# A change to a kernel

A Trainium2 kernel in raw Bass for eight cores. Each change is traced through the code before it is run; then its result is given, and at the end why.

## The inputs

From the reference program:

~~~python
D_MODEL = 1024
BATCH = 8
SEQ = 2048
DEPTH = 4
N_MIXERS = 2
N_A = (DEPTH + 1) // 2
N_B = DEPTH // 2
CONV_WIDTH = 31
POOL_WINDOWS = (2, 4, 8, 16)
N_POOL_GROUPS = len(POOL_WINDOWS)
POOL_GROUP = D_MODEL // N_POOL_GROUPS
D_FF = int(math.ceil(8 * D_MODEL / 3 / 256) * 256)
DN_ALPHA = float((2 * DEPTH) ** 0.25)
DN_BETA = float((8 * DEPTH) ** -0.25)
LN_EPS = 1e-5
kernel_name = "hybrid_conformer_conv_multiscale_pool_deepnorm"
def setup_inputs(seed: int = 0) -> dict:
    key = jax.random.key(seed)
    ks = jax.random.split(key, 24)
    f32 = jnp.float32
    D, C = D_MODEL, POOL_GROUP
    nrm = lambda k, shape, s: (jax.random.normal(k, shape, f32) * s).astype(f32)
    return {
        "x": nrm(ks[0], (BATCH, SEQ, D), 1.0),
        "a_w_in": nrm(ks[1], (N_A, D, 2 * D), D ** -0.5),
        "a_b_in": nrm(ks[2], (N_A, 2 * D), 0.01),
        "a_w_dw": nrm(ks[3], (N_A, CONV_WIDTH, 1, D), CONV_WIDTH ** -0.5),
        "a_b_dw": nrm(ks[4], (N_A, D), 0.01),
        "a_ln_g": 1.0 + nrm(ks[5], (N_A, D), 0.01),
        "a_ln_b": nrm(ks[6], (N_A, D), 0.01),
        "a_w_out": nrm(ks[7], (N_A, D, D), DN_BETA * D ** -0.5),
        "a_b_out": nrm(ks[8], (N_A, D), 0.01),
        "p_w": nrm(ks[9], (N_B, N_POOL_GROUPS, C, C), DN_BETA * C ** -0.5),
        "p_b": nrm(ks[10], (N_B, N_POOL_GROUPS, C), 0.01),
        "p_scale": 1.0 + nrm(ks[11], (N_B, D), 0.01),
        "ffn_w_gate": nrm(ks[12], (DEPTH, D, D_FF), D ** -0.5),
        "ffn_w_up": nrm(ks[13], (DEPTH, D, D_FF), D ** -0.5),
        "ffn_w_down": nrm(ks[14], (DEPTH, D_FF, D), DN_BETA * D_FF ** -0.5),
        "ln1_g": 1.0 + nrm(ks[15], (DEPTH, D), 0.01),
        "ln1_b": nrm(ks[16], (DEPTH, D), 0.01),
        "ln2_g": 1.0 + nrm(ks[17], (DEPTH, D), 0.01),
        "ln2_b": nrm(ks[18], (DEPTH, D), 0.01),
    }
~~~

## The kernel

This version passes the check below. Parts that the changes do not touch are left out, as marked.

~~~python
import contextlib
import numpy as np
import concourse.bass as bass
import concourse.mybir as mybir
from concourse.bass_utils import run_bass_kernel_spmd
F32 = mybir.dt.float32
BF16 = mybir.dt.bfloat16
AF = mybir.ActivationFunctionType
ALU = mybir.AluOpType
D = 1024
SEQ = 2048
NB = 8
DEPTH = 4
DFF = 2816
NJ = DFF // 128
HJ = NJ // 2
KW = 31
ALPHA = float((2 * DEPTH) ** 0.25)
EPS = 1e-5
POOL_W = (2, 4, 8, 16)
NS = 2 * DEPTH
NGU, NWD, NMR, NX8, NDD = 4, 3, 2, 3, 3
XG = 528
XR = 3 * XG + 524
C_ONE, C_PAR, C_MASK = 0, 128, 256
C_LN = C_MASK + 16
C_BO = C_LN + 128
C_BIN = C_BO + 16
C_CV = C_BIN + 32
C_PL = C_CV + 96
C_INV = C_PL + 32
NC = C_INV + 64
def is_conv(i):
    return (i // 2) % 2 == 0
def norm_slots(N, kind):
    out = [[("sum", N), ("mean", N), ("var", N), ("rstd", N), ("sub", N, 0), ("sub", N, 1)],
           [("sub", N, 2), ("sub", N, 3), ("mlt", N, 0), ("mlt", N, 1)],
           [(kind, N, 0), (kind, N, 1), ("mlt", N, 2), ("mlt", N, 3), ("sub", N, 4), ("sub", N, 5)],
           [(kind, N, 2), (kind, N, 3), ("sub", N, 6), ("sub", N, 7), ("mlt", N, 4), ("mlt", N, 5)],
           [("mlt", N, 6), ("mlt", N, 7)] + [(kind, N, c) for c in range(4, 8)]]
    return out
def ip(i, c):
    at = 3 if i == 1 else 1
    first = {0: [("w8", i, 0)] if i != 1 else [], at: [("xl", i, 0, 0), ("xl", i, 0, 1)], at + 1: [("xl", i, 1, 0)]}
    return [("ipg", i, c), ("ipv", i, c), ("glu", i, c)] + first.get(c, [])
def cv(i, c):
    nxt = [("w8", i, c + 1)] if c < 7 else [("w8", 1, 0)] if i == 0 else []
    nxt += [("xl", i, c + 1, 1)] * (c < 7) + [("xl", i, c + 2, 0)] * (c < 6)
    return [("cv", i, c)] + nxt + [("sqr", ("cl", i), c), ("acc", ("cl", i), c)]
def out_proj(i, d):
    N = ("n1", i)
    return [("out", i, d), ("sqr", N, d)] + ([("acc", N, d - 1)] if d else []) + ([("acc", N, 7)] if d == 7 else [])
def put(slots, first, parts):
    for q, part in enumerate(parts):
        slots[first + q] += part
def stage_slots(s):
    slots = []
    for h in range(2):
        slots += [[("gu", s, h * HJ + j)] for j in range(HJ)]
        if h == 1 and s == NS - 1:
            break
        for d in range(8):
            slots.append([("dn", s, h, d)])
            if h == 1:
                slots[-1] += [("sqr", ("n2", s), d)] + ([("acc", ("n2", s), d - 1)] if d else [])
    if s < NS - 1:
        slots[-1].append(("acc", ("n2", s), 7))
    i = s + 1
    if s:
        N = ("n2", s - 1)
        if s < NS - 1 and is_conv(i):
            put(slots, 0, norm_slots(N, "fin"))
            put(slots, 5, [[("fx", N, c) for c in range(4)], [("fx", N, c) for c in range(4, 8)]])
        else:
            put(slots, 0, norm_slots(N, "fx"))
    if s == NS - 1:
        return slots
    if s == 0:
        put(slots, 0, [cv(1, 0)[-2:] + cv(1, 1)[-2:] + cv(1, 2)] + [cv(1, c) for c in range(3, 8)])
        put(slots, 1, [[("xp", 1, 2 * q), ("xp", 1, 2 * q + 1)] for q in range(4)])
        put(slots, 7, norm_slots(("cl", 1), "fin"))
        first = 13
    elif is_conv(i):
        put(slots, 5, [ip(i, c) for c in range(8)])
        put(slots, 8, [cv(i, c) for c in range(8)])
        put(slots, 16, norm_slots(("cl", i), "fin"))
        first = 21
    else:
        parts = [("ph", i)] * (i % 2 == 0) + [("pl", i, g, part) for g in range(4) for part in range(g + 2)]
        put(slots, 5, [parts[2 * q:2 * q + 2] for q in range(8)])
        put(slots, 9, [[("pm", i, d)] for d in range(8)])
        put(slots, 13, [[("sqr", ("n1", i), d), ("acc", ("n1", i), d)] for d in range(8)])
        first = None
    if first is not None:
        put(slots, first, [out_proj(i, 2 * q) + out_proj(i, 2 * q + 1) for q in range(4)])
        put(slots, first + 4, norm_slots(("n1", i), "fin"))
    else:
        put(slots, 21, norm_slots(("n1", i), "fin"))
    return slots
def start_steps():
    out = [("cast", 0, c) for c in range(8)]
    for c in range(8):
        out += ip(0, c) + (cv(0, c - 2) if c > 1 else []) + [("xp", 0, c)]
        if 1 <= c <= 4:
            out += [("ldx", 2 * c - 2), ("ldx", 2 * c - 1)]
        if c >= 4:
            out += [("cast", 1, 2 * c - 8), ("cast", 1, 2 * c - 7)]
    out += ip(1, 0) + cv(0, 6) + ip(1, 1) + cv(0, 7)
    def some(kind, N, cs):
        return [(kind, N, c) for c in cs]
    def done(N, cs):
        return [x for c in cs for x in (("mlt", N, c), ("fin", N, c))]
    N = ("cl", 0)
    out += ip(1, 2)[:1] + [("sum", N), ("mean", N), ("var", N), ("rstd", N)] + some("sub", N, range(4)) + ip(1, 2)[1:]
    out += done(N, range(3)) + some("sub", N, (4,)) + ip(1, 3) + done(N, (3, 4)) + some("sub", N, (5, 6)) + ip(1, 4)
    out += done(N, (5, 6)) + some("sub", N, (7,)) + done(N, (7,)) + ip(1, 5)
    for d in range(8):
        out += out_proj(0, d)
    N = ("n1", 0)
    out += ip(1, 6)[:1] + [("sum", N), ("mean", N), ("var", N), ("rstd", N)] + some("sub", N, range(2)) + ip(1, 6)[1:]
    out += some("sub", N, (2,)) + done(N, range(2)) + some("sub", N, (3,)) + ip(1, 7) + cv(1, 0)[:-2]
    out += done(N, (2, 3)) + some("sub", N, range(4, 6)) + cv(1, 1)[:-2] + some("sub", N, (6, 7))
    out += some("mlt", N, range(4, 8)) + some("fin", N, range(4, 8))
    return out
def end_steps():
    out = []
    parts = [[] for _ in range(8)]
    for n in range(2):
        N = ("n2", NS - 1, n)
        for q in range(4):
            out += [("dq", n, q)]
            for d in (2 * q, 2 * q + 1):
                out += [("sqr", N, d)] + ([("acc", N, d - 1)] if d else [])
            out += ([("acc", N, 7)] if q == 3 else []) + parts[q]
        parts = norm_slots(N, "fx")
        parts = [parts[0], parts[1], parts[2], parts[3] + parts[4]]
    return out + [x for part in parts for x in part]
ORDER = start_steps() + [x for s in range(NS) for slot in stage_slots(s) for x in slot] + end_steps()
UNIT = {}
for _s in ORDER:
    if _s[0] == "gu":
        _names = [("gate",) + _s[1:], ("up",) + _s[1:]]
    elif _s[0] == "sum":
        _names = [("sumS", _s[1]), ("sumQ", _s[1])]
    elif _s[0] in ("dn", "dq", "ipg", "ipv", "cv", "out", "pm"):
        _names = [_s]
    else:
        _names = []
    for _n in _names:
        UNIT[_n] = len(UNIT)
def incs(step):
    kind = step[0]
    if kind in ("cast", "glu", "w8", "sub"):
        return {"v_" + kind: 1}
    if kind == "sqr":
        return {"a_sq": 1}
    if kind == "acc":
        return {"v_s": 1, "v_q": 1} if step[2] else {}
    if kind == "var":
        return {"v_t": 1}
    if kind == "rstd":
        return {"a_ln": 1, "a_rs": 1}
    if kind == "mlt":
        return {"v_mul": 1}
    if kind == "fin":
        return {"a_st": 1} if step[1][0] == "cl" else {"a_xb": 1}
    if kind in ("fx", "xp"):
        return {"a_x": 1}
    if kind == "ph":
        return {"v_pl": 1}
    if kind == "pl":
        g, part = step[2], step[3]
        if part == 0:
            return {"v_pl": 5}
        return {"v_pl": 4 if part == g + 1 and step[1] % 2 == 0 else 1}
    if kind == "pm":
        return {"v_pz": 1}
    return {}
AT = {}
_run = {}
for _s in ORDER:
    for _n, _i in incs(_s).items():
        _run[_n] = _run.get(_n, 0) + _i
        AT[_n, _s] = _run[_n]
MR = {}
MR_END = {}
X8I = {}
X8_CV = {}
DDI = {}
DDV = {}
for _s in ORDER:
    if _s[0] == "ipg" and _s[1] > 1 or _s[0] == "out" and _s[2] % 2 == 0 or _s[0] == "pm" and _s[2] == 0:
        MR_END[len(MR)] = {"ipg": ("ipv",) + _s[1:], "out": ("out", _s[1], _s[2] + 1), "pm": ("pm", _s[1], 7)}[_s[0]]
        MR[_s] = len(MR)
    if _s[0] == "xl":
        X8_CV[len(X8I)] = ("cv", _s[1], _s[2])
# ... lines 197 to 201 left out
GLUS = [_s for _s in ORDER if _s[0] == "glu"]
W8S = [_s for _s in ORDER if _s[0] == "w8"]
PMS = [_s for _s in ORDER if _s[0] == "pm"]
CLS = [_s[1] for _s in ORDER if _s[0] == "sum" and _s[1][0] == "cl"]
def pair(N):
    return N[1] % 2
def norm_row(N):
    return 2 * (N[1] // 2) + (0 if N[0] == "n1" else 1)
def out_of(i):
    return ("out", i, 7) if is_conv(i) else ("pm", i, 7)
def build():
    nc = bass.Bass("TRN2", target_bir_lowering=False, dynamic_dma_scratch_size=8192)
    CL, PL = (0, 2), (1, 3)
    def dram(name, shape, kind="ExternalInput"):
        return nc.dram_tensor(name, list(shape), F32, kind=kind).ap()
# ... lines 217 to 225 left out
    ud = nc.dram_tensor("ud", [2, 2, 8, 2, 16, 8, XG], BF16, kind="Internal")
    es = contextlib.ExitStack()
    with es:
        def sb(name, shape, dt=F32):
            return es.enter_context(nc.sbuf_tensor("sb_" + name, list(shape), dt))
        def sem(name):
            return es.enter_context(nc.semaphore("s_" + name))
        x = [sb(f"x{p}", [128, 8, 1024]) for p in range(2)]
        xb = [sb(f"xb{p}", [128, 8, 1024], BF16) for p in range(2)]
        h = sb("h", [128, HJ, 1024], BF16)
        gu = sb("gu", [128, NGU, 2048], BF16)
        wd = sb("wd", [128, NWD, HJ * 128], BF16)
        mr = sb("mr", [128, NMR, 2048], BF16)
# ... lines 239 to 251 left out
        hb = sb("hb", [128, 2, 8])
        sbp = sb("sbp", [128, 2, 8])
        ps = es.enter_context(nc.psum_tensor("ps", [128, 8, 512], F32))
        ones = cst[:, C_ONE:C_ONE + 128]
        par = cst[:, C_PAR:C_PAR + 128]
        mask = cst[:, C_MASK:C_MASK + 16]
        lnc = cst[:, C_LN:C_LN + 128].rearrange("p (n a c) -> p n a c", n=8, a=2)
        bo = cst[:, C_BO:C_BO + 16].rearrange("p (l c) -> p l c", l=2)
        bin_ = cst[:, C_BIN:C_BIN + 32].rearrange("p (l a c) -> p l a c", l=2, a=2)
        cvc = cst[:, C_CV:C_CV + 96].rearrange("p (l a c) -> p l a c", l=2, a=3)
        plc = cst[:, C_PL:C_PL + 32].rearrange("p (l a c) -> p l a c", l=2, a=2)
        inv = cst[:, C_INV:C_INV + 64].rearrange("p (g h c) -> p g h c", g=4, h=2)
        zz = sg[:].bitcast(BF16)[:, 0:256]
        w8f = w8[:].bitcast(F32).rearrange("p a b c -> p (a b c)")
        xh = w8f[:, 0:128].rearrange("p (c h n) -> p c h n", c=8, h=2)
        fx8 = w8f[:, 128:160].rearrange("p (c h n) -> p c h n", c=2, h=2)
        st = co[:].bitcast(BF16).rearrange("p a b -> p (a b)").rearrange("p (c n) -> p c n", c=8)
        xbf = [xb[p][:].bitcast(F32).rearrange("p a b -> p (a b)") for p in range(2)]
        ta = x8[:].bitcast(F32).rearrange("p a b c -> p (a b c)")[:, 0:2080].rearrange("p (c h n) -> p c h n", c=2, h=2)
        tb = [xbf[p][:, 0:2080].rearrange("p (c h n) -> p c h n", c=2, h=2) for p in range(2)]
        d_c, d_tab, d_z = sem("d_c"), sem("d_tab"), sem("d_z")
        d_x = [[sem(f"d_x{p}{c}") for c in range(8)] for p in range(2)]
        d_win = [sem(f"d_win{c}") for c in range(8)]
        d_gu = [sem(f"d_gu{n}") for n in range(NGU)]
        d_wd = [sem(f"d_wd{n}") for n in range(NWD)]
        d_mr = [sem(f"d_mr{n}") for n in range(NMR)]
        d_wt = [sem(f"d_wt{d}") for d in range(8)]
        d_dd = [sem(f"d_dd{n}") for n in range(NDD)]
        d_x8 = [sem(f"d_x8{n}") for n in range(NX8)]
        d_y = sem("d_y")
        full = [sem(f"full{n}") for n in range(4)]
        free = [sem(f"free{n}") for n in range(4)]
        v_z, v_k, v_cast, v_glu, v_w8, v_s, v_q, v_t, v_sub, v_mul, v_pl, v_pz = (
            sem(n) for n in ("v_z", "v_k", "v_cast", "v_glu", "v_w8", "v_s", "v_q", "v_t", "v_sub", "v_mul", "v_pl", "v_pz"))
        a_sq, a_ln, a_rs, a_st, a_xb, a_x = (sem(n) for n in ("a_sq", "a_ln", "a_rs", "a_st", "a_xb", "a_x"))
        NK = 4
        def bank(unit, n):
            return ps[:, 2 * (UNIT[unit] % 4) + n, :]
        def both(unit):
            b = 2 * (UNIT[unit] % 4)
            return ps[:, b:b + 2, :].rearrange("p a n -> p (a n)")
        def filled(unit):
            return full[UNIT[unit] % 4], UNIT[unit] // 4 + 1
        def emptied(unit):
            return free[UNIT[unit] % 4], UNIT[unit] // 4 + 1
        wdf = wd[:].rearrange("p a n -> p (a n)")
        def win_home(i, c):
            if i > 1:
                return mr[:, MR["ipg", i, c] % NMR, :]
            return mr[:, c, :] if c < 2 else gu[:, c - 2, :] if c < 6 else wdf[:, (c - 6) * 2048:(c - 5) * 2048]
        def ud_rows(i, c):
            return (((i // 4) * 2 + i % 2) * 8 + c) * 2 * 128 * XG
        def tail_home(d):
            if d < 3:
                return wd[:, (16 * NS - 8 + d) % NWD, :]
            if d < 7:
                return gu[:, (NJ * NS - 7 + d) % NGU, 0:HJ * 128]
            return mr[:, 0, 0:HJ * 128]
        def cols(N, t):
            return t[:, N[2] * 512:(N[2] + 1) * 512] if len(N) > 2 else t
        def norm_tile(N, c):
            p = pair(N)
            if N[0] != "cl":
                return cols(N, x[p][:, c, :])
            return co[:, c, :] if c < 4 else xbf[p][:, (c - 4) * 1024:(c - 3) * 1024]
        def norm_bufs(N):
            f = xbf[pair(N)]
            if N[0] == "cl":
                return [cs_sq[:]], cs_s[:], cs_q[:]
            return ([cols(N, f[:, 0:1024]), cols(N, f[:, 1024:2048])], cols(N, f[:, 2048:3072]),
                    cols(N, f[:, 3072:4096]))
        def stat(N, t):
            return t[:, 0:512] if N[0] == "cl" else t
        def sum_bank(N, name):
            u = (name, N)
            return bank(u, 0) if N[0] == "cl" or len(N) > 2 else both(u)
        block = es.enter_context(nc.Block())
        @block.tensor
        def _(e):
            def product(unit, lhs, rhs, n_k):
                for k in range(n_k):
                    for n in range(2):
                        ins = e.matmul(bank(unit, n), lhs(k), rhs(k, n), start=(k == 0), stop=(k == n_k - 1))
                return ins
            for step in ORDER:
                kind = step[0]
                if kind == "gu":
                    s, j = step[1], step[2]
                    p = s % 2
                    J = NJ * s + j
                    e.wait_ge(d_gu[J % NGU], 16 * (J // NGU + 1))
                    if j == 0:
                        for k in range(8):
                            e.wait_ge(a_xb, AT["a_xb", ("fin", ("n1", s), k)])
                    for half, name in enumerate(("gate", "up")):
                        u = (name, s, j)
                        e.wait_ge(free[UNIT[u] % 4], UNIT[u] // 4)
                        product(u, lambda k: gu[:, J % NGU, half * 1024 + k * 128:half * 1024 + (k + 1) * 128],
                                lambda k, n: xb[p][:, k, n * 512:(n + 1) * 512], 8).then_inc(full[UNIT[u] % 4], 1)
                elif kind == "dn":
                    s, hh, d = step[1:]
                    n_w = 16 * s + 8 * hh + d
                    e.wait_ge(d_wd[n_w % NWD], 16 * (n_w // NWD + 1))
                    e.wait_ge(free[UNIT[step] % 4], UNIT[step] // 4)
                    for k in range(HJ):
                        if d == 0:
                            e.wait_ge(*emptied(("up", s, hh * HJ + k)))
                        for n in range(2):
                            ins = e.matmul(bank(step, n), wd[:, n_w % NWD, k * 128:(k + 1) * 128],
                                           h[:, k, n * 512:(n + 1) * 512], start=(k == 0), stop=(k == HJ - 1))
                    ins.then_inc(full[UNIT[step] % 4], 1)
                elif kind == "dq":
                    n, q = step[1], step[2]
                    e.wait_ge(free[UNIT[step] % 4], UNIT[step] // 4)
                    for d in (2 * q, 2 * q + 1):
                        if n == 0:
                            e.wait_ge(d_wt[d], 16)
                        for k in range(HJ):
                            if n == 0 and d == 0:
                                e.wait_ge(*emptied(("up", NS - 1, HJ + k)))
                            ins = e.matmul(bank(step, d % 2), tail_home(d)[:, k * 128:(k + 1) * 128],
                                           h[:, k, n * 512:(n + 1) * 512], start=(k == 0), stop=(k == HJ - 1))
                    ins.then_inc(full[UNIT[step] % 4], 1)
                elif kind in ("ipg", "ipv"):
                    i, c = step[1], step[2]
# ... lines 377 to 384 left out
                    if UNIT[step] >= 4:
                        e.wait_ge(free[UNIT[step] % 4], UNIT[step] // 4)
                    for k in range(8):
                        if kind == "ipg" and c == 0 and i < 2:
                            e.wait_ge(v_cast, AT["v_cast", ("cast", i, k)])
                        elif kind == "ipg" and c == 0:
                            e.wait_ge(a_xb, AT["a_xb", ("fin", ("n2", i - 2), k)])
                        for n in range(2):
                            ins = e.matmul(bank(step, n), wi[:, off + k * 128:off + (k + 1) * 128],
                                           xb[p][:, k, n * 512:(n + 1) * 512], start=(k == 0), stop=(k == 7))
                    ins.then_inc(full[UNIT[step] % 4], 1)
                elif kind == "cv":
                    i, c = step[1], step[2]
                    e.wait_ge(v_w8, AT["v_w8", ("w8", i, c)])
                    e.wait_ge(free[UNIT[step] % 4], UNIT[step] // 4)
                    for r in range(2):
                        u = X8I[i, c, r]
                        e.wait_ge(d_x8[u % NX8], 16 * (u // NX8 + 1))
                        for m in range(4):
                            for g in range(4):
                                ins = e.matmul(bank(step, r)[g * 32:(g + 1) * 32, :],
                                               w8[:, (r * 4 + g) * 4 + m, :, :].rearrange("p a b -> p (a b)"),
                                               x8[:, u % NX8, g, 12 - 4 * m:12 - 4 * m + 512],
                                               start=(m == 0), stop=(m == 3))
                    ins.then_inc(full[UNIT[step] % 4], 1)
                elif kind == "sum":
                    N = step[1]
                    _, s_, q_ = norm_bufs(N)
                    for name, src, done in (("sumS", s_, v_s), ("sumQ", q_, v_q)):
                        u = (name, N)
                        e.wait_ge(done, AT["v_s" if name == "sumS" else "v_q", ("acc", N, 7)])
                        e.wait_ge(free[UNIT[u] % 4], UNIT[u] // 4)
                        for n in range(1 if len(N) > 2 else 2):
                            if N[0] == "cl":
                                ins = e.matmul(bank(u, 0), par, src[:, n * 512:(n + 1) * 512], start=(n == 0), stop=(n == 1))
                            else:
                                ins = e.matmul(bank(u, n), ones, src[:, n * 512:(n + 1) * 512], start=True, stop=True)
                        ins.then_inc(full[UNIT[u] % 4], 1)
                elif kind == "out":
                    i, d = step[1], step[2]
                    m = MR["out", i, d - d % 2]
                    e.wait_ge(d_mr[m % NMR], 16 * (m // NMR + 1))
                    e.wait_ge(free[UNIT[step] % 4], UNIT[step] // 4)
                    for k in range(8):
                        if d == 0 and k % 2 == 0:
                            for c in (k, k + 1):
                                q = DDI["fin", ("cl", i), c]
                                e.wait_ge(d_dd[q % NDD], DDV[q])
                        for n in range(2):
                            ins = e.matmul(bank(step, n), mr[:, m % NMR, (d % 2) * 1024 + k * 128:(d % 2) * 1024 + (k + 1) * 128],
                                           st[:, k, n * 512:(n + 1) * 512], start=(k == 0), stop=(k == 7))
                    ins.then_inc(full[UNIT[step] % 4], 1)
                elif kind == "pm":
                    i, d = step[1], step[2]
# ... lines 439 to 441 left out
                    e.wait_ge(v_pl, AT["v_pl", ("pl", i, g, g + 1)])
                    e.wait_ge(free[UNIT[step] % 4], UNIT[step] // 4)
                    product(step, lambda k: mr[:, m % NMR, (g * 2 + k) * 256 + (d % 2) * 128:(g * 2 + k) * 256 + (d % 2) * 128 + 128],
                            lambda k, n: st[:, 2 * g + k, n * 512:(n + 1) * 512], 2).then_inc(full[UNIT[step] % 4], 1)
        @block.scalar
        def _(e):
# ... lines 448 to 450 left out
            for step in ORDER:
                kind = step[0]
                if kind == "gu":
                    s, j = step[1], step[2]
                    u = ("gate", s, j)
                    e.wait_ge(*filled(u))
                    if prev_up is not None:
                        e.wait_ge(*emptied(prev_up))
                    else:
                        e.wait_ge(d_z, 32)
                    e.activation(out=sg[:], in_=both(u), func=AF.Silu).then_inc(free[UNIT[u] % 4], 1)
                    prev_up = ("up", s, j)
                elif kind == "ipg":
                    i, c = step[1], step[2]
# ... lines 465 to 468 left out
                    e.activation(out=th[:], in_=both(step), func=AF.Tanh, bias=hb[:, i // 4, c:c + 1],
                                 scale=0.5).then_inc(free[UNIT[step] % 4], 1)
                elif kind == "ipv":
                    i, c = step[1], step[2]
# ... lines 473 to 475 left out
                    e.activation(out=vv[:], in_=both(step), func=AF.Identity, bias=bin_[:, i // 4, 0, c:c + 1],
                                 scale=1.0).then_inc(free[UNIT[step] % 4], 1)
                elif kind == "cv":
                    i, c = step[1], step[2]
# ... lines 480 to 484 left out
                    z = norm_tile(("cl", i), c)
                    b = cvc[:, i // 4, 0, 2 * c:2 * c + 2]
                    e.activation(out=z[:, 0:512], in_=bank(step, 0), func=AF.Identity, bias=b[:, 0:1], scale=1.0)
                    e.activation(out=z[:, 512:1024], in_=bank(step, 1), func=AF.Identity, bias=b[:, 1:2],
                                 scale=1.0).then_inc(free[UNIT[step] % 4], 1)
                elif kind == "sqr":
                    N, c = step[1], step[2]
                    sq, s_, q_ = norm_bufs(N)
                    if N[0] == "n2":
                        e.wait_ge(*emptied(("dq", N[2], c // 2) if len(N) > 2 else ("dn", N[1], 1, c)))
                        if c == 0:
                            e.wait_ge(*filled(("up", N[1], NJ - 1)))
                    elif N[0] == "cl":
                        e.wait_ge(*emptied(("cv", N[1], c)))
                        if c == 0 and N[1]:
                            e.wait_ge(v_mul, AT["v_mul", ("mlt", CLS[CLS.index(N) - 1], 7)])
                    elif is_conv(N[1]):
                        e.wait_ge(*emptied(("out", N[1], c)))
# ... lines 503 to 506 left out
                    if c > len(sq):
                        e.wait_ge(v_q, AT["v_q", ("acc", N, c - len(sq))])
                    e.activation(out=sq[(c - 1) % len(sq)] if c else q_, in_=norm_tile(N, c),
                                 func=AF.Square).then_inc(a_sq, 1)
                elif kind == "mean":
                    N = step[1]
                    u = ("sumS", N)
                    e.wait_ge(*filled(u))
                    e.activation(out=stat(N, norm_bufs(N)[1]), in_=sum_bank(N, "sumS"), func=AF.Copy).then_inc(free[UNIT[u] % 4], 1)
                elif kind == "rstd":
                    N = step[1]
                    q_ = stat(N, norm_bufs(N)[2])
                    e.wait_ge(*emptied(("sumQ", N)))
                    e.activation(out=q_, in_=q_, func=AF.Ln, bias=EPS, scale=1.0).then_inc(a_ln, 1)
                    e.wait_ge(a_ln, AT["a_ln", step])
                    e.activation(out=q_, in_=q_, func=AF.Exp, scale=-0.5).then_inc(a_rs, 1)
                elif kind == "fin" and step[1][0] == "cl":
                    N, c = step[1], step[2]
                    n = DDI[step]
                    z = norm_tile(N, c)
                    ln = cvc[:, N[1] // 4, 1:3, 2 * c:2 * c + 2]
                    e.wait_ge(v_mul, AT["v_mul", ("mlt", N, c)])
                    if n >= NDD:
                        e.wait_ge(d_dd[n % NDD], DDV[n - NDD])
                    e.activation(out=dd[:, n % NDD, 0:512], in_=z[:, 0:512], func=AF.Silu, bias=ln[:, 1, 0:1], scale=ln[:, 0, 0:1])
                    e.activation(out=dd[:, n % NDD, 512:1024], in_=z[:, 512:1024], func=AF.Silu, bias=ln[:, 1, 1:2],
                                 scale=ln[:, 0, 1:2]).then_inc(a_st, 1)
                elif kind == "fin":
                    N, c = step[1], step[2]
                    p = pair(N)
                    ln = lnc[:, norm_row(N)]
                    e.wait_ge(v_mul, AT["v_mul", ("mlt", N, c if c < 4 else 7)])
                    e.activation(out=xb[p][:, c, :], in_=x[p][:, c, :], func=AF.Identity, bias=ln[:, 1, c:c + 1],
                                 scale=ln[:, 0, c:c + 1]).then_inc(a_xb, 1)
                elif kind == "fx":
                    N, c = step[1], step[2]
                    p = pair(N)
                    ln = (lnd if N[1] // 2 == 1 else lnc)[:, norm_row(N)]
                    e.wait_ge(v_mul, AT["v_mul", ("mlt", N, c)])
                    e.activation(out=norm_tile(N, c), in_=norm_tile(N, c), func=AF.Identity, bias=ln[:, 1, c:c + 1],
                                 scale=ln[:, 0, c:c + 1]).then_inc(a_x, 1)
                elif kind == "xp":
                    i, c = step[1], step[2]
                    e.wait_ge(v_cast, AT["v_cast", ("cast", i, c)])
                    e.activation(out=x[i][:, c, :], in_=x[i][:, c, :], func=AF.Identity, bias=bo[:, 0, c:c + 1],
                                 scale=ALPHA).then_inc(a_x, 1)
                elif kind == "pm":
                    i, d = step[1], step[2]
                    n = PMS.index(step)
                    e.wait_ge(*filled(step))
                    if n:
                        e.wait_ge(v_pz, n)
                    if d == 0:
                        e.wait_ge(v_glu, sum(1 for g in GLUS if g[1] < i))
                    e.activation(out=vv[:], in_=both(step), func=AF.Identity, bias=sbp[:, i // 4, d:d + 1],
                                 scale=plc[:, i // 4, 0, d:d + 1]).then_inc(free[UNIT[step] % 4], 1)
        @block.vector
        def _(e):
# ... lines 565 to 573 left out
            for step in ORDER:
                kind = step[0]
                if kind == "cast":
                    i, c = step[1], step[2]
                    e.wait_ge(d_x[i][c], 16)
                    e.tensor_copy(out=xb[i][:, c, :], in_=x[i][:, c, :]).then_inc(v_cast, 1)
                elif kind == "glu":
                    i, c = step[1], step[2]
# ... lines 582 to 588 left out
                elif kind == "w8":
# ... lines 590 to 592 left out
                    if n:
                        e.wait_ge(*filled(("cv",) + W8S[n - 1][1:]))
                    e.tensor_tensor(out=w8[:], in0=mask.unsqueeze(1).unsqueeze(3).to_broadcast([128, 32, 16, 2]),
                                    in1=tab[:, c, :, :].unsqueeze(2).to_broadcast([128, 32, 16, 2]),
                                    op=ALU.mult).then_inc(v_w8, 1)
                elif kind == "acc" and step[2]:
# ... lines 599 to 602 left out
                    elif N[0] == "cl":
                        e.wait_ge(*emptied(("cv", N[1], c)))
                    elif is_conv(N[1]):
                        e.wait_ge(*emptied(("out", N[1], c)))
                    else:
                        e.wait_ge(v_pz, AT["v_pz", ("pm", N[1], c)])
                    if c > 1:
                        e.wait_ge(v_s, AT["v_s", ("acc", N, c - 1)])
                    e.tensor_tensor(out=s_, in0=s_ if c > 1 else norm_tile(N, 0), in1=norm_tile(N, c), op=ALU.add).then_inc(v_s, 1)
                    e.wait_ge(a_sq, AT["a_sq", ("sqr", N, c)])
                    if c > 1:
                        e.wait_ge(v_q, AT["v_q", ("acc", N, c - 1)])
                    e.tensor_tensor(out=q_, in0=q_, in1=sq[(c - 1) % len(sq)], op=ALU.add).then_inc(v_q, 1)
                elif kind == "var":
                    N = step[1]
                    _, s_, q_ = norm_bufs(N)
                    mean, var = stat(N, s_), stat(N, q_)
                    u = ("sumQ", N)
                    e.wait_ge(*emptied(("sumS", N)))
                    e.wait_ge(*filled(u))
                    e.tensor_tensor(out=var, in0=mean, in1=mean, op=ALU.mult).then_inc(v_t, 1)
                    e.wait_ge(v_t, AT["v_t", step])
                    e.tensor_tensor(out=var, in0=sum_bank(N, "sumQ"), in1=var, op=ALU.subtract).then_inc(free[UNIT[u] % 4], 1)
                elif kind in ("sub", "mlt"):
                    N, c = step[1], step[2]
# ... lines 628 to 634 left out
                    else:
                        e.wait_ge(a_rs, AT["a_rs", ("rstd", N)])
                        e.wait_ge(v_sub, AT["v_sub", ("sub", N, c)])
                        e.tensor_tensor(out=z, in0=z, in1=t, op=ALU.mult).then_inc(v_mul, 1)
                elif kind == "out":
                    i, d = step[1], step[2]
                    p = i % 2
                    e.wait_ge(a_x, AT["a_x", ("xp", i, d) if i < 2 else ("fx", ("n2", i - 2), d)])
                    e.wait_ge(*filled(step))
                    e.tensor_tensor(out=x[p][:, d, :], in0=x[p][:, d, :], in1=both(step), op=ALU.add).then_inc(free[UNIT[step] % 4], 1)
                elif kind == "ph":
                    e.wait_ge(*filled(("cv", step[1] - 1, 7)))
                    e.memset(xh, 0.0).then_inc(v_pl, 1)
                elif kind == "pl":
# ... lines 649 to 658 left out
                    if part == 0:
                        if g == 0:
                            e.wait_ge(*filled(("cv", i - 1 if is_conv(i - 1) else i - 2, 7)))
                            e.wait_ge(*filled(out_of(i - 1)))
                        e.wait_ge(a_x, AT["a_x", ("fx", ("n2", i - 2), 2 * g + 1)])
# ... lines 664 to 687 left out
                elif kind == "pm":
# ... lines 689 to 691 left out
                    e.scalar_tensor_tensor(out=x[p][:, d, :], in0=x[p][:, d, :], scalar=ALPHA, in1=vv[:], op0=ALU.mult,
                                           op1=ALU.add).then_inc(v_pz, 1)
                elif kind == "gu":
                    s, j = step[1], step[2]
                    u = ("up", s, j)
                    hh = j // HJ
                    if j % HJ == 0 and s + hh:
                        e.wait_ge(*filled(("dn", s, 0, 7) if hh else ("dn", s - 1, 1, 7)))
                    e.wait_ge(*emptied(("gate", s, j)))
                    e.wait_ge(*filled(u))
                    e.tensor_tensor(out=h[:, j % HJ, :], in0=both(u), in1=sg[:], op=ALU.mult).then_inc(free[UNIT[u] % 4], 1)
                elif kind == "dq":
                    n, q = step[1], step[2]
                    row = lnd[:, norm_row(("n1", NS - 1))]
                    e.wait_ge(*filled(step))
                    e.wait_ge(*emptied(("dn", NS - 1, 0, 2 * q + 1)))
                    for d in (2 * q, 2 * q + 1):
                        xs = x[1][:, d, n * 512:(n + 1) * 512]
                        ins = e.scalar_tensor_tensor(out=xs, in0=bank(step, d % 2), scalar=row[:, 1, d:d + 1], in1=xs,
                                                     op0=ALU.add, op1=ALU.add)
                    ins.then_inc(free[UNIT[step] % 4], 1)
                elif kind == "dn":
                    s, hh, d = step[1:]
                    p = s % 2
                    xs = x[p][:, d, :]
                    row = lnd[:, norm_row(("n1", s))]
                    e.wait_ge(*filled(step))
                    if hh == 0:
                        if d % 4 == 0:
                            e.wait_ge(a_xb, AT["a_xb", ("fin", ("n1", s), d + 3)])
                        e.scalar_tensor_tensor(out=xs, in0=xs, scalar=row[:, 0, d:d + 1], in1=both(step), op0=ALU.mult,
                                               op1=ALU.add).then_inc(free[UNIT[step] % 4], 1)
                    else:
                        e.wait_ge(*emptied(("dn", s, 0, d)))
                        e.scalar_tensor_tensor(out=xs, in0=both(step), scalar=row[:, 1, d:d + 1], in1=xs, op0=ALU.add,
                                               op1=ALU.add).then_inc(free[UNIT[step] % 4], 1)
        @block.gpsimd
        def _(e):
            for step in ORDER:
                kind = step[0]
                if kind == "gu":
                    s, j = step[1], step[2]
                    J = NJ * s + j
                    if J < NGU:
                        e.wait_ge(*filled(("ipv", 1, 2 + J)))
                    else:
                        e.wait_ge(*filled(("up", (J - NGU) // NJ, (J - NGU) % NJ)))
                    e.dma_start(out=gu[:, J % NGU, :], in_=wgu_d[s // 2][j]).then_inc(d_gu[J % NGU], 16)
                elif kind == "dn":
                    s, hh, d = step[1:]
# ... lines 742 to 747 left out
                    e.dma_start(out=wd[:, n % NWD, :], in_=wd_d[s // 2][hh, d]).then_inc(d_wd[n % NWD], 16)
                elif kind == "ipg" and step[1] == 0:
                    c = step[2]
                    if c in (2, 3):
# ... lines 752 to 754 left out
                    e.dma_start(out=win_home(0, c), in_=win_d[0][c]).then_inc(d_win[c], 16)
                elif kind == "dq" and step[1] == 0:
                    for d in (2 * step[2], 2 * step[2] + 1):
                        if d < 3:
                            e.wait_ge(*filled(("dn", NS - 1, 0, 5 + d)))
                        elif d < 7:
                            e.wait_ge(*filled(("up", NS - 1, NJ - 7 + d)))
                        else:
                            e.wait_ge(*filled(out_of(NS - 1)))
# ... lines 764 to 771 left out
        def _(e):
# ... lines 773 to 779 left out
            for step in ORDER:
# ... lines 781 to 824 left out
                elif kind == "fx" and step[1][1] >= NS - 2:
                    N, c = step[1], step[2]
                    e.wait_ge(a_x, AT["a_x", step])
                    e.dma_start(out=cols(N, y_d[pair(N), :, c * 1024:(c + 1) * 1024]), in_=norm_tile(N, c)).then_inc(d_y, 16)
            e.wait_ge(d_y, 16 * 24)
    return nc
def _rows(v):
    v = np.asarray(v, np.float32)
    return np.moveaxis(v.reshape(v.shape[:-1] + (8, 128)), -1, 0)
def _strips(v):
    v = np.asarray(v, np.float32)
    v = v.reshape(v.shape[:-1] + (8, 16, 2, 4))
    v = np.moveaxis(v, (-1, -3), (0, 1))
    v = np.repeat(v.reshape((64,) + v.shape[2:]), 2, axis=0)
    return v.reshape(v.shape[:-2] + (16,))
# ... lines 840 to 847 left out
    ln = np.stack([np.stack([f(inputs[f"ln{w}_g"]), f(inputs[f"ln{w}_b"])], 1) for w in (1, 2)], 1).reshape(8, 2, D)
# ... lines 849 to 887 left out
_CACHE = {}
def _get_nc():
    if "nc" not in _CACHE:
        _CACHE["nc"] = build()
    return _CACHE["nc"]
# ... lines 893 to 909 left out
~~~

## The check

Each version is built for the chip and then run in the instruction-level simulator with its race detector on. The run must end, and the outputs must be finite and agree with the reference within bounds. A version can fail by a data race, a semaphore race, a deadlock, NaN or inf, wrong values, a read of memory that it has not written, or a refusal by the build. The simulator fills memory that was never written with NaN and refuses most reads of bytes that still belong to an earlier tile. The race detector takes semaphore waits and drains, with what follows from them, as order. Queue order serves between TensorE's matmuls and transposes, except in the row-tile case below; on another engine it does not order a compute instruction's write after an earlier compute instruction's read, whatever the distance. It also counts as data races, when nothing orders them, two engines on one PSUM bank and 32-partition quadrant, reads included; two matmuls from different row tiles of one tiling mode into one bank and quadrant; and two Pool instructions in which different Q7 cores both read or both write the same 16 partitions, the cores being counted from each operand's start partition. A wait on an engine's compute instruction covers its earlier compute instructions. Most reads of SBUF or PSUM bytes last written under another tensor's name are refused, padding included.

## Change 1, to the kernel above

~~~diff
--- before.py
+++ after.py
@@ -57,6 +57,8 @@
     slots = []
     for h in range(2):
         slots += [[("gu", s, h * HJ + j)] for j in range(HJ)]
+        if s == 0 and h == 0:
+            slots[1].append(("cv", 1, 1))
         if h == 1 and s == NS - 1:
             break
         for d in range(8):
@@ -116,11 +118,12 @@
     out += done(N, (5, 6)) + some("sub", N, (7,)) + done(N, (7,)) + ip(1, 5)
     for d in range(8):
         out += out_proj(0, d)
-    N = ("n1", 0)
-    out += ip(1, 6)[:1] + [("sum", N), ("mean", N), ("var", N), ("rstd", N)] + some("sub", N, range(2)) + ip(1, 6)[1:]
-    out += some("sub", N, (2,)) + done(N, range(2)) + some("sub", N, (3,)) + ip(1, 7) + cv(1, 0)[:-2]
-    out += done(N, (2, 3)) + some("sub", N, range(4, 6)) + cv(1, 1)[:-2] + some("sub", N, (6, 7))
-    out += some("mlt", N, range(4, 8)) + some("fin", N, range(4, 8))
+    A, B = ("n1", 0, 0), ("n1", 0, 1)
+    out += ip(1, 6)[:1] + [("sum", A), ("mean", A), ("var", A), ("rstd", A)] + some("sub", A, range(4)) + ip(1, 6)[1:]
+    out += [("sum", B), ("mean", B), ("var", B), ("rstd", B)] + done(A, range(4)) + some("sub", A, range(4, 8))
+    out += ip(1, 7) + cv(1, 0)[:-2] + done(A, range(4, 8))
+    out += [("gu4", 0)] + some("sub", B, range(4)) + done(B, range(4)) + some("sub", B, range(4, 8)) + done(B, range(4, 8))
+    out += cv(1, 1)[1:-2]
     return out
 def end_steps():
     out = []
@@ -138,7 +141,9 @@
 ORDER = start_steps() + [x for s in range(NS) for slot in stage_slots(s) for x in slot] + end_steps()
 UNIT = {}
 for _s in ORDER:
-    if _s[0] == "gu":
+    if _s[0] == "gu4":
+        _names = [(_k, 0, _j) for _j in range(2) for _k in ("gate", "up")]
+    elif _s[0] == "gu" and _s[1:] not in ((0, 0), (0, 1)):
         _names = [("gate",) + _s[1:], ("up",) + _s[1:]]
     elif _s[0] == "sum":
         _names = [("sumS", _s[1]), ("sumQ", _s[1])]
@@ -267,6 +272,7 @@
         fx8 = w8f[:, 128:160].rearrange("p (c h n) -> p c h n", c=2, h=2)
         st = co[:].bitcast(BF16).rearrange("p a b -> p (a b)").rearrange("p (c n) -> p c n", c=8)
         xbf = [xb[p][:].bitcast(F32).rearrange("p a b -> p (a b)") for p in range(2)]
+        hf = h[:].bitcast(F32).rearrange("p a b -> p (a b)")
         ta = x8[:].bitcast(F32).rearrange("p a b c -> p (a b c)")[:, 0:2080].rearrange("p (c h n) -> p c h n", c=2, h=2)
         tb = [xbf[p][:, 0:2080].rearrange("p (c h n) -> p c h n", c=2, h=2) for p in range(2)]
         d_c, d_tab, d_z = sem("d_c"), sem("d_tab"), sem("d_z")
@@ -315,7 +321,7 @@
                 return cols(N, x[p][:, c, :])
             return co[:, c, :] if c < 4 else xbf[p][:, (c - 4) * 1024:(c - 3) * 1024]
         def norm_bufs(N):
-            f = xbf[pair(N)]
+            f = hf if N[:2] == ("n1", 0) else xbf[pair(N)]
             if N[0] == "cl":
                 return [cs_sq[:]], cs_s[:], cs_q[:]
             return ([cols(N, f[:, 0:1024]), cols(N, f[:, 1024:2048])], cols(N, f[:, 2048:3072]),
@@ -335,7 +341,23 @@
                 return ins
             for step in ORDER:
                 kind = step[0]
-                if kind == "gu":
+                if kind == "gu4":
+                    for n in range(2):
+                        for j in range(2):
+                            if n == 0:
+                                e.wait_ge(d_gu[j], 16)
+                            for half, name in enumerate(("gate", "up")):
+                                u = (name, 0, j)
+                                if n == 0:
+                                    e.wait_ge(free[UNIT[u] % 4], UNIT[u] // 4)
+                                for k in range(8):
+                                    if j == 0 and half == 0:
+                                        e.wait_ge(a_xb, AT["a_xb", ("fin", ("n1", 0, n), k)])
+                                    ins = e.matmul(bank(u, n), gu[:, j, half * 1024 + k * 128:half * 1024 + (k + 1) * 128],
+                                                   xb[0][:, k, n * 512:(n + 1) * 512], start=(k == 0), stop=(k == 7))
+                                if n == 1:
+                                    ins.then_inc(full[UNIT[u] % 4], 1)
+                elif kind == "gu" and step[1:] not in ((0, 0), (0, 1)):
                     s, j = step[1], step[2]
                     p = s % 2
                     J = NJ * s + j
@@ -412,7 +434,7 @@
                     _, s_, q_ = norm_bufs(N)
                     for name, src, done in (("sumS", s_, v_s), ("sumQ", q_, v_q)):
                         u = (name, N)
-                        e.wait_ge(done, AT["v_s" if name == "sumS" else "v_q", ("acc", N, 7)])
+                        e.wait_ge(done, AT["v_s" if name == "sumS" else "v_q", ("acc", N[:2] if N[0] == "n1" else N, 7)])
                         e.wait_ge(free[UNIT[u] % 4], UNIT[u] // 4)
                         for n in range(1 if len(N) > 2 else 2):
                             if N[0] == "cl":
@@ -535,8 +557,8 @@
                     N, c = step[1], step[2]
                     p = pair(N)
                     ln = lnc[:, norm_row(N)]
-                    e.wait_ge(v_mul, AT["v_mul", ("mlt", N, c if c < 4 else 7)])
-                    e.activation(out=xb[p][:, c, :], in_=x[p][:, c, :], func=AF.Identity, bias=ln[:, 1, c:c + 1],
+                    e.wait_ge(v_mul, AT["v_mul", ("mlt", N, c if c < 4 or N[:2] == ("n1", 0) else 7)])
+                    e.activation(out=cols(N, xb[p][:, c, :]), in_=norm_tile(N, c), func=AF.Identity, bias=ln[:, 1, c:c + 1],
                                  scale=ln[:, 0, c:c + 1]).then_inc(a_xb, 1)
                 elif kind == "fx":
                     N, c = step[1], step[2]
@@ -718,7 +740,7 @@
                     e.wait_ge(*filled(step))
                     if hh == 0:
                         if d % 4 == 0:
-                            e.wait_ge(a_xb, AT["a_xb", ("fin", ("n1", s), d + 3)])
+                            e.wait_ge(a_xb, AT["a_xb", ("fin", ("n1", s) if s else ("n1", 0, 1), d + 3)])
                         e.scalar_tensor_tensor(out=xs, in0=xs, scalar=row[:, 0, d:d + 1], in1=both(step), op0=ALU.mult,
                                                op1=ALU.add).then_inc(free[UNIT[step] % 4], 1)
                     else:
~~~

### Trace

1. The diff, hunk by hunk.
 - `stage_slots`: `("cv", 1, 1)` is appended to `slots[1]` of stage 0.
 - `start_steps`: norm `("n1", 0)` is split into column halves A and B. A step `("gu4", 0)` is added, and `cv(1, 1)[:-2]` is replaced by `cv(1, 1)[1:-2]` at the end.
 - `UNIT`: `gu4` takes four units, and gu (0,0) and (0,1) take none.
 - `hf`: an f32 view of `h`, used by `norm_bufs` for `("n1", 0)`.
 - PE: `gu4` branch, and gu (0,0) and (0,1) are skipped.
 - PE `sum`: waits use `N[:2]` for n1.
 - ACT `fin`: works on column halves and waits on its own c.
 - Vector `dn`: waits on fin of B for s = 0.

2. `hf`. `h` is [128, 11, 1024] bf16, which is 5632 f32 per partition. The bufs use floats 0:4096, which are `h[:, 0:8]`. Float k lies in row k // 512, so s_ is rows 4 and 5 and q_ is rows 6 and 7. Writes come from sqr, acc, mean, var and rstd under the tensor's own name, before the reads. Can Vector's `gu` write of `h[:, 4]` overtake its own earlier `sub` read of the mean? That gu waits on `filled(u)`. Ahead of the PE product behind it, PE waited in `gu4`, at n = 1, for `a_xb` of every fin of B. Each fin waited for `v_mul`, whose instruction follows the sub through `v_sub`. The order holds.

3. Sums in halves. For A, `range(1 if len(N) > 2 else 2)` gives one matmul into `bank(u, 0)`. `src` is already cut by `cols` to 512 columns, so `src[:, 0:512]` is in bounds. The accs are still recorded under `("n1", 0)`, and the changed wait looks up `N[:2]`, so the key exists. For `("n2", 7, n)` the full N is kept, as that step's acc is keyed. `mean` rewrites only half A of s_, after `filled`; B reads its own half. Closed.

4. `fin` in halves. `fin` of (A, c) waits for `mlt` (A, c), then reads `norm_tile` and writes 512 columns of `xb[0][:, c]`. `xb[0]` earlier held the `cl` tiles c = 4..7. Their last readers, the cl fins on ACT, raised `a_st`. The dd traffic and its `d_dd` counts gate `out`, whose result feeds n1. The sync lines that issue that traffic are left out. Nothing printed shows a race.

5. `gu4` on PE. Units in order: gate 0, up 0, gate 1, up 1; call them U to U+3, so all four bank pairs are held. At n = 0 each waits for `free`, and both banks of the pair belong to the unit. At n = 1 the last matmul increments `full` once. Each bank starts at k = 0 and stops at k = 7. The weights are awaited by `d_gu[j]` ≥ 16. GpSimd issues these at its steps gu (0,0) and (0,1), waiting only for `ipv` (1,2) and (1,3), which PE runs earlier. GpSimd has no branch for `gu4`, so it does not stall there. Closed.

6. Where `cv(1, 1)` now stands. `cv(1, 1)` expands to `("cv",1,1)`, `("w8",1,2)`, `("xl",1,2,1)`, `("xl",1,3,0)`, sqr and acc. The slice `[1:-2]` leaves the w8 and the two xl at the end of the start steps, and drops the cv itself. The cv is appended to `slots[1]`, right behind gu (0,1). The later `put(slots, 0, [cv(1, 0)[-2:] + cv(1, 1)[-2:] + cv(1, 2)] + ...)` is unchanged. It fills `slots[0]` with: gu (0,0), sqr cl 0, acc cl 0, sqr cl 1, acc cl 1, `cv` (1,2), `w8` (1,3), xl, sqr 2, acc 2. Slot 1 then reads: gu (0,1), `cv` (1,1), `cv` (1,3), and so on. So in ORDER `cv` (1,2) precedes `cv` (1,1), as do the sqr and acc of c = 1.

7. Units after gu4. No unit lies between, since the B steps after `gu4` are sub, mlt and fin. So `cv` (1,2) is U+4, `cv` (1,1) is U+5 and `cv` (1,3) is U+6. `full[(U+5) % 4]` reaches `(U+5) // 4 + 1` only by PE's own increment for `cv` (1,1); up (0,0), unit U+1, brings it one short.

8. Can Vector pass `w8` (1,2)? Its branch has `e.wait_ge(*filled(("cv",) + W8S[n - 1][1:]))`. W8S follows ORDER. The one before (1,2) is (1,1), out of `cv(1, 0)[:-2]`. So Vector waits for `filled(("cv", 1, 1))`. PE runs ORDER: after `gu4` its next step is `cv` (1,2), which begins with `e.wait_ge(v_w8, AT["v_w8", ("w8", i, c)])` for (1,2). That increment is the very Vector instruction that is waiting. PE cannot reach `cv` (1,1) behind it. Vector's queue is in order and the wait blocks it. The two wait for each other.

9. Could a different increment satisfy either wait? `v_w8` rises by one per w8 step on Vector only, and the target count includes (1,2) itself. `full` of that slot rises next only from `cv` (1,1) on PE. Neither has another source. PE also needs `free[U % 4]` for `cv` (1,2), which ACT gives at gu (0,0); that does not break the cycle.

10. ACT independently. In slot 0 its sqr for c = 1 runs `e.wait_ge(*emptied(("cv", N[1], c)))`. That increment comes from ACT's own activation of `cv` (1,1), which lies in slot 1, later on the same queue. ACT would wait for itself even if the first cycle were absent. This confirms the misplacement.

11. Remaining places. The `dn` wait of (0,0,d) names fin of B, key `("fin", ("n1", 0, 1), d + 3)`, which exists; A's fins are earlier in ACT's count. The later waits on AT for n1 with s = 0 occur only in PE's `gu` at j == 0, which is skipped for s = 0 at h = 0, so no lookup of `("fin", ("n1", 0), k)` remains there. At h = 1 j starts at 11. No build error follows from the keys.

12. Weighing. Everything before `w8` (1,2) shows no race in printed lines, and the operands are legal. The cycle of PE `cv` (1,2) and Vector `w8` (1,2) is certain on every schedule, and ACT's wait on itself is a second one. The forecast is a deadlock during the run, after the first norm of n1.

Verdict before the run: it deadlocks (chance of passing: 3 in 100).

### Result

The version deadlocked.

~~~text
DeadlockException: Deadlock detected!
simulate(): machine quiescent with 5 timeline(s) still parked — deadlock:
  Core 0: PE waits for DVE, DVE waits for PE.
  Core 0: PE is stuck at I-1216 (EventSemaphore, just before kernel.py:427): s_v_w8 (Sem163) is 10 and must be >= 11. DVE I-15174 (TensorTensor, kernel.py:617) would add 1, but comes 1 instruction after I-15173, where DVE is stuck; 21 more instructions would add to it.
  Core 0: DVE is stuck at I-15173 (EventSemaphore, just before kernel.py:617): s_full0 (Sem151) is 15 and must be >= 16. PE I-1287 (Matmult, kernel.py:427) would add 1, but comes 71 instructions after I-1216, where PE is stuck; 155 more instructions would add to it.
  Core 0: SP is stuck at I-18870 (EventSemaphore, just before kernel.py:833): s_full0 (Sem151) is 15 and must be >= 16. PE I-1287 (Matmult, kernel.py:427) would add 1, but comes 71 instructions after I-1216, where PE is stuck; 155 more instructions would add to it.
  Core 0: PL is stuck at I-18060 (EventSemaphore, just before kernel.py:761): s_full3 (Sem154) is 14 and must be >= 16. PE I-1251 (Matmult, kernel.py:427) would add 1, but comes 35 instructions after I-1216, where PE is stuck; 156 more instructions would add to it.
  Core 0: ACT is stuck at I-13117 (EventSemaphore, just before kernel.py:531): s_free0 (Sem155) is 14 and must be >= 16. DVE I-15177 (TensorTensor, kernel.py:724) would add 1, but comes 4 instructions after I-15173, where DVE is stuck; 156 more instructions would add to it.
~~~

## Trying a fix

Steps 6, 8 and 10 found it: PE I-1216 needs s_v_w8 11, DVE I-15173 needs s_full0 16 from I-1287, the misplaced `cv` (1,1). It must follow gu (0,0), which frees gate 0's banks, yet precede sqr 1 and `cv` (1,2): slot 0's head, not slot 1.

~~~diff
--- before.py
+++ after.py
@@ -59,5 +59,5 @@
         slots += [[("gu", s, h * HJ + j)] for j in range(HJ)]
         if s == 0 and h == 0:
-            slots[1].append(("cv", 1, 1))
+            slots[0].append(("cv", 1, 1))
         if h == 1 and s == NS - 1:
             break
~~~

`cv` (1,1) becomes U+4 and needs only gate 0's free, which ACT gives at gu (0,0) without Vector. Its full count then releases `w8` (1,2), Vector's gu (0,0) and `cv` (1,2), U+5; sqr 1 finds its tile written. Counts follow from ORDER. The remaining risk is a race in the split norm or its scratch in `h`, hidden so far by the stop, or in a left-out wait; a pass is likelier. Chance of passing: 82 in 100.

The patched version passed the check.

The run confirms that `slots[0]` cures the fault in the simulator; the patched version was not run on a chip. It gives up no part of the change: `cv` (1,1) still follows `gu4`, and the norm stays in halves. The forecast's "needs only gate 0's free" is false: PE also waits for `v_w8` of (1,1) and for two `d_x8` counts. The race risk it named in the split norm did not show.

## Why change 1 failed

Each engine runs its list in order, and one blocked wait holds all behind it. PE waited at `cv` (1,2) for `w8` (1,2), with `cv` (1,1) behind that wait; Vector waited before `w8` (1,2) for `cv` (1,1). In the passing kernel, `cv(1, 1)[:-2]` kept `cv` (1,1) ahead of `w8` (1,2) and of `cv` (1,2), so both waits pointed backwards in the order. A chip would hang too: the Trainium skill's page "Debugging Trainium Hangs" lists an unsatisfiable set of semaphore waits as a cause of hangs.

The trace in hindsight. Step 8 decided it, with step 6 giving the order; step 9's check that no other increment serves is borne out by the message. Step 10's second fault, ACT waiting on its own later `cv` (1,1) activation, is in the message too: DVE's gu (0,0) gives `s_free0` only the 15th count, and the 16th is ACT's own activation. The patched version lacks it, since `cv` (1,1) precedes its sqr.

Step 7's units agree with the message. Step 4 rested on left-out sync lines; the patched version keeps that code and passed, which settles its doubt for the simulator only.

To carry over. When one step of a chain is moved within a hand-made order list, write out the resulting order and check that no wait, such as w8 on the preceding cv, depends through the engines' queues on a step behind itself. Where every wait points backwards in the list, no such cycle can arise; a wait that points forwards needs the queues followed.
